# A change to a kernel

A Trainium2 kernel in raw Bass. Each change is traced through the code before it is run; then its result is given, and at the end why.

## The inputs

From the reference program:

~~~python
D_MODEL = 1024
BATCH = 1
SEQ = 1024
DEPTH = 1
HG_HEADS = 4
HG_DK = 128
HG_DV = 128
HG_WIDTH = HG_HEADS * HG_DK
HG_CHUNK = 64
DA_HEADS = 4
DA_HEAD = 64
DA_VDIM = 2 * DA_HEAD
DA_QK_WIDTH = DA_HEADS * 2 * DA_HEAD
DA_WIDTH = DA_HEADS * DA_VDIM
Q_BLOCK = 128
ROPE_THETA = 10000.0
N_GROUPS = 4
EXPERTS_PER_GROUP = 8
N_EXPERTS = N_GROUPS * EXPERTS_PER_GROUP
TOP_K = 2
D_FF_EXPERT = 512
MOE_BLOCK = 128
EPS = 1e-6
IN_COLS = 4 * HG_WIDTH + 2 * DA_QK_WIDTH + DA_WIDTH + 2 * D_MODEL
HEAD_DIM = 64
MIX_WIDTH = D_MODEL
A_HEADS = (MIX_WIDTH // 2) // HEAD_DIM
A_KV_HEADS = 2
A_GROUP = A_HEADS // A_KV_HEADS
B_HEADS = (MIX_WIDTH // 2) // HEAD_DIM
WINDOW = 128
BLOCK = 128
D_FF = 4 * D_MODEL
A_Q_W = A_HEADS * HEAD_DIM
A_KV_W = A_KV_HEADS * HEAD_DIM
B_W = B_HEADS * HEAD_DIM
IN_SPLITS = tuple(np.cumsum([A_Q_W, A_KV_W, A_KV_W, B_W, B_W, B_W]).tolist())
IN_WIDTH = A_Q_W + 2 * A_KV_W + 3 * B_W + B_HEADS
_drawn_inputs = setup_inputs
def setup_inputs(seed=0):
    out = dict(first_inputs(seed))
    for name, value in second_inputs(seed + 1).items():
        if name != "x":
            out[name + "_2"] = value
    return out
def setup_inputs(seed=0):
    import zlib
    import numpy as np
    out = dict(_drawn_inputs(seed))
    spreads = {}
    factors = {'hg_out_norm': 3.116,
     'b_router_group': 3.491,
     'attn_norm_g_2': 5.658,
     'q_norm_a_2': 8.0,
     'k_norm_a_2': 8.0,
     'sink_logits_2': 193.978,
     'q_norm_b_2': 8.0,
     'k_norm_b_2': 8.0,
     'mlp_norm_g_2': 3.506}
    for name, (base, spread) in spreads.items():
        noise = np.random.default_rng([zlib.crc32(name.encode()), seed]).standard_normal(out[name].shape)
        drawn = base * np.exp(spread * noise) if base else spread * noise
        out[name] = __import__('jax').numpy.asarray(drawn.astype(out[name].dtype))
    for name, factor in factors.items():
        out[name] = (out[name] * factor).astype(out[name].dtype)
    return out
~~~

## The kernel

This version passes the check below. Parts that the changes do not touch are left out, as marked.

~~~python
from contextlib import ExitStack
import math
import numpy as np
import concourse.bass as bass
import concourse.mybir as mybir
from concourse.alu_op_type import AluOpType as ALU
ACT = mybir.ActivationFunctionType
AX = mybir.AxisListType
F32, F32R, BF16, I32 = mybir.dt.float32, mybir.dt.float32r, mybir.dt.bfloat16, mybir.dt.int32
P = 128
S, D = 1024, 1024
NT, ND = S // P, D // P
# ... lines 13 to 15 left out
HG_H, HG_D, CHUNK = 4, 128, 64
NCH = S // CHUNK
DA_H, DA_D = 4, 64
# ... lines 19 to 21 left out
TOPK = 2
NBLK = (S * TOPK + NE * (P - 1)) // P
# ... lines 24 to 26 left out
HD, AH, AKV, BH = 64, 8, 2, 8
# ... lines 28 to 31 left out
def chain(eng, sem):
    n = [0]
    def done(ins):
        n[0] += 1
        ins.then_inc(sem, 1)
        return n[0]
    def then(ins):
        eng.wait_ge(sem, done(ins))
# ... lines 40 to 53 left out
class Env:
    def __init__(self, nc, ctx, dram):
# ... lines 56 to 59 left out
        self.pair = [ctx.enter_context(nc.psum_tensor(f"banks{i}", [P, 2 * N], F32)) for i in range(4)]
        self.bank = [self.pair[i // 2][:, i % 2 * N:i % 2 * N + N] for i in range(8)]
# ... lines 62 to 67 left out
        self.xres = at("xres", XRES, [P, NT, D])
        self.ident = at("ident", CONST, [P, P])
# ... lines 70 to 73 left out
    def sem(self, name):
        self.nsem += 1
        self.sems.append(self.nc.alloc_semaphore(name=f"{name}_{self.nsem}"))
        return self.sems[-1]
    def recycle_sems(self):
        self.nc.clear_and_free_semaphores([s for s in self.sems if s not in self.kept_sems])
        self.nc.all_engine_barrier()
        self.sems, self.kept_sems = self.kept_sems, []
class Prelude:
# ... lines 83 to 90 stand in the diff
        self.raw = [at(f"first_raw{i}", kb, [P, ND // 2, N]) for i, kb in enumerate(raw_kb)]
        self.hi, self.lo = at("first_hi", hi_kb, [P, ND, N], F32R), at("first_lo", lo_kb, [P, ND, N], F32R)
# ... lines 93 to 99 stand in the diff
        self.link = sem(link_name)
    def raw_of(self, k):
        return self.raw[k // 4][:, k % 4, :]
    def load_half(self, eng, i):
        src = self.w[4 * i * P:4 * (i + 1) * P, self.cols:self.cols + N].rearrange("(k p) c -> p k c", p=P)
# ... lines 105 to 119 stand in the diff
        return x[:, 4 * h:4 * h + 4, t * P:(t + 1) * P]
    def turned_part(self, t, h):
        return self.v.bank[self.bank(t, h)].rearrange("p (c t) -> p c t", c=4)
    def act_high(self, act, t):
        for h in range(2):
            act.wait_ge(self.turned, 2 * t + h + 1)
            act.activation(self.part(self.v.act_hi, t, h), self.turned_part(t, h), ACT.Copy).then_inc(self.act_hi_done, 1)
    def act_low(self, dve, t):
        for h in range(2):
            dve.wait_ge(self.act_hi_done, 2 * t + h + 1)
            dve.tensor_tensor(self.part(self.v.act_lo, t, h), self.turned_part(t, h), self.part(self.v.act_hi, t, h).bitcast(F32),
                              ALU.subtract).then_inc(self.act_lo_done, 1)
    def root(self, act, t):
# ... lines 133 to 150 stand in the diff
            if t >= 2:
                pe.wait_ge(self.act_lo_done, 2 * (t - 2) + h + 1)
            for c in range(4):
                k = 4 * h + c
                mm = pe.transpose(self.v.bank[self.bank(t, h)][:, c * P:(c + 1) * P], self.xs(t)[:, k * P:(k + 1) * P], self.v.ident[:, :])
            mm.then_inc(self.turned, 1)
    def multiply(self, pe, t):
        rows_ = slice(t * P, (t + 1) * P)
        hi, lo, out = self.v.act_hi, self.v.act_lo, self.v.bank[t % 2][:, :]
        pe.wait_ge(self.act_lo_done, 2 * t + 2)
        if t >= 2:
# ... lines 162 to 172 stand in the diff
        self.turn(pe, 0)
# ... lines 174 to 179 stand in the diff
        self.junk = v.mem.at("junk", FREE + 64, [P, D])
    def xs(self, t):
        return self.v.xres[:, t, :]
    def sync(self, sp):
# ... lines 184 to 191 stand in the diff
            rows_(t)
    def square(self, act, t):
        act.wait_ge(self.rows_in[t], 16)
        if t:
# ... lines 196 to 247 stand in the diff
            act.wait_ge(self.squared, t)
        if t >= self.XS:
# ... lines 250 to 296 stand in the diff
        self.first, self.last, self.b0 = first, last, b0
        self.after = None
        self.units = NT if kind == "nat" else 2 * (cols // P)
class Ring:
    def __init__(self, v):
        self.v = v
        self.landed = [v.sem(f"w_landed{i}") for i in range(RING)]
        self.hi_done, self.lo_done = v.sem("w_hi_done"), v.sem("w_lo_done")
# ... lines 305 to 308 left out
    def high_first(self, act):
        for i in range(RING):
            act.wait_ge(self.landed[i], 16)
            act.activation(self.v.w_hi[:, i, :], self.v.w_raw[:, i, :], ACT.Copy).then_inc(self.hi_done, 1)
    def low_first(self, pool):
        for i in range(RING):
            pool.wait_ge(self.hi_done, i + 1)
            pool.tensor_tensor(self.v.w_lo[:, i, :], self.v.w_raw[:, i, :], self.v.w_hi[:, i, :].bitcast(F32), ALU.subtract).then_inc(self.lo_done, 1)
# ... lines 317 to 319 left out
class LastColumns:
    XS = 4
    def __init__(self, v, w, gain, act, raw_kb, hi_kb, lo_kb, gain_kb, junk_kb, xs_kb, start, free, freed):
        at, sem = v.mem.at, v.sem
        self.v, self.w, self.gain, self.act, self.start, self.free, self.freed = v, w, gain, act, start, free, freed
        self.raw = at("last_raw", raw_kb, [P, ND, N])
        self.hi, self.lo = at("last_hi", hi_kb, [P, ND, N], F32R), at("last_lo", lo_kb, [P, ND, N], F32R)
        self.gain_b, self.junk = at("gain_b", gain_kb, [P, D]), at("junk", junk_kb, [P, D])
        self.xs = at("xs", xs_kb, [P, self.XS, D])
        small = CONST + 5.5
        self.ss, self.ms, self.rt, self.r, self.tmp = (at(f"last_r{i}", small + 0.0625 * i, [P, NT]) for i in range(5))
        self.landed, self.gain_in = [sem(f"last_landed{i}") for i in range(2)], sem("gain_in")
        self.hi_done, self.lo_done = sem("last_hi_done"), sem("last_lo_done")
        self.out_done, self.added, self.squared = sem("last_out"), sem("last_added"), sem("last_squared")
        self.ms_done, self.rt_done, self.xs_done, self.turned = sem("ms_done"), sem("rt_done"), sem("xs_done"), sem("turned")
    def load(self, sp):
# ... lines 336 to 340 left out
        sp.dma_start(self.gain_b[:, :], self.gain.broadcast_to([P, D])).then_inc(self.gain_in, 16)
    def high(self, act):
        for k in range(ND):
            act.wait_ge(self.landed[k // 4], 16)
            act.activation(self.hi[:, k, :], self.raw[:, k, :], ACT.Copy).then_inc(self.hi_done, 1)
    def low(self, pool):
        for k in range(ND):
            pool.wait_ge(self.hi_done, k + 1)
            pool.tensor_tensor(self.lo[:, k, :], self.raw[:, k, :], self.hi[:, k, :].bitcast(F32), ALU.subtract).then_inc(self.lo_done, 1)
    def multiply(self, pe, t):
        hi, lo = self.act
# ... lines 352 to 368 left out
    def square(self, act, t):
        act.wait_ge(self.added, t + 1)
        if t:
            act.wait_ge(self.squared, t)
        act.activation(self.junk[:, :], self.v.xres[:, t, :], ACT.Square, accum_out=self.ss[:, t:t + 1]).then_inc(self.squared, 1)
        act.wait_ge(self.ms_done, t + 1)
        act.activation(self.rt[:, t:t + 1], self.ms[:, t:t + 1], ACT.Sqrt).then_inc(self.rt_done, 1)
    def norm(self, dve, then, t):
        if t == 0:
            dve.wait_ge(self.gain_in, 16)
        c = slice(t, t + 1)
        dve.wait_ge(self.squared, t + 1)
        dve.tensor_scalar(self.ms[:, c], self.ss[:, c], 1.0 / D, EPS, ALU.mult, ALU.add).then_inc(self.ms_done, 1)
        dve.wait_ge(self.rt_done, t + 1)
        inverse_root(dve, then, self.r[:, c], self.ms[:, c], self.rt[:, c], self.tmp[:, c])
        if t >= self.XS:
            dve.wait_ge(self.turned, 2 * (t - self.XS + 1))
        dve.scalar_tensor_tensor(out=self.xs[:, t % self.XS, :], in0=self.v.xres[:, t, :], scalar=self.r[:, c], in1=self.gain_b[:, :],
                                 op0=ALU.mult, op1=ALU.mult).then_inc(self.xs_done, 1)
# ... lines 388 to 401 left out
def dense_stage(v, tiles, dve_program, act_steps=None, act_after=None, sp_before=None, sp_steps=None, sems=None, prelude=None, tail=None, ring=None, head=None):
    nc, sem = v.nc, v.sem
    started = RING if ring else 0
    ring = ring or Ring(v)
    landed, hi_done, lo_done, used = ring.landed, ring.hi_done, ring.lo_done, sem("w_used")
    ready, free = sems
    act_steps, sp_steps = act_steps or {}, sp_steps or {}
    turns = [(tile, range(tile.units), n) for n, tile in enumerate(tiles)]
    with nc.Block() as block:
# ... lines 411 to 440 left out
        def _(act):
            def high(act, i):
                cols = turns[i][0].cols
                act.wait_ge(landed[i % RING], arrived[i])
                if i >= RING:
                    act.wait_ge(*spent[i - RING])
                act.activation(v.w_hi[:, i % RING, :cols], v.w_raw[:, i % RING, :cols], ACT.Copy).then_inc(hi_done, 1)
# ... lines 448 to 461 left out
        def _(pool):
            def low(pool, i):
                cols = turns[i][0].cols
                pool.wait_ge(hi_done, i + 1)
                pool.tensor_tensor(v.w_lo[:, i % RING, :cols], v.w_raw[:, i % RING, :cols],
                                   v.w_hi[:, i % RING, :cols].bitcast(F32), ALU.subtract).then_inc(lo_done, 1)
# ... lines 468 to 483 left out
        def _(pe):
# ... lines 485 to 494 left out
            for i, (tile, units, n) in enumerate(turns):
# ... lines 496 to 498 left out
                hi, lo = tile.act
# ... lines 500 to 528 left out
class Heads:
    def __init__(self, v, name, dst, heads, at_kb):
        at, sem = v.mem.at, v.sem
# ... lines 532 to 534 left out
        self.rt = at(name + "_rt", at_kb + 2.25, [P, NT, heads])
# ... lines 536 to 538 left out
    def take(self, dve, then, bank, t, free):
        x = self.dst(t)
        src = bank.rearrange("p (h d) -> p h d", h=self.h)
        dve.tensor_copy(x, src).then_inc(free, 1)
# ... lines 543 to 549 left out
    def root(self, act):
        act.wait_ge(self.ms_done, 1)
        act.activation(self.rt[:, :, :], self.ss[:, :, :], ACT.Sqrt).then_inc(self.rt_done, 1)
# ... lines 553 to 555 left out
    def scale(self, dve, then, t, gain):
# ... lines 557 to 587 left out
class GateColumns:
    def __init__(self, v):
        at, sem = v.mem.at, v.sem
# ... lines 591 to 593 left out
        self.hi = [at(f"gate_hi{i}", RINGS + 8 + 4 * i, [P, ND, P], F32R) for i in range(2)]
        self.lo = [at(f"gate_lo{i}", RINGS + 16 + 4 * i, [P, ND, P], F32R) for i in range(2)]
        self.staged = at("gate_staged", CONST + 2, [P, 2, N])
        self.landed = [sem(f"gate_w_landed{i}") for i in range(2)]
        self.hi_done, self.lo_done = sem("gate_hi_done"), sem("gate_lo_done")
        self.ready, self.read = sem("gate_ready"), sem("gate_read")
        self.stored = [sem(f"gate_stored{i}") for i in range(2)]
        self.drop_to = 2 * HG_BLOCKS + 12
    def raw_of(self, b):
        return (self.raw[b % 2] if b else self.raw_first)[:, :, :]
# ... lines 604 to 615 left out
    def high(self, act, b):
        act.wait_ge(self.landed[b % 2], 16 * (b // 2 + 1))
        if b >= 2:
            act.wait_ge(self.ready, 2 * (b - 1))
        act.activation(self.hi[b % 2][:, :, :], self.raw_of(b), ACT.Copy).then_inc(self.hi_done, 1)
    def low(self, pool, b):
        pool.wait_ge(self.hi_done, b + 1)
        pool.tensor_tensor(self.lo[b % 2][:, :, :], self.raw_of(b), self.hi[b % 2][:, :, :].bitcast(F32), ALU.subtract).then_inc(self.lo_done, 1)
# ... lines 624 to 651 left out
def project1_stage(v):
    nc, at, sem, d = v.nc, v.mem.at, v.sem, v.d
# ... lines 654 to 664 left out
    SLOTS = 2
# ... lines 666 to 668 left out
    ready, free = sem("bank_ready"), sem("bank_free")
# ... lines 670 to 693 left out
    def rows_of(x):
# ... lines 695 to 718 left out
    def dve_program(dve):
        done, then = chain(dve, link)
        def copy(name, dst):
            for b in range(8):
                n = 8 * index[name] + b + 1
                dve.wait_ge(ready, n)
                dve.tensor_copy(dst(b), v.bank[b][:, :]).then_inc(free, 1)
        MEANWHILE = 4
        def norm(name, heads, gain, before, meanwhile=None):
            n = 8 * index[name]
            for t in range(NT) if n else ():
                dve.wait_ge(ready, n + t + 1)
                heads.take(dve, then, v.bank[t][:, :], t, free)
            dve.wait_ge(free, n + NT)
            for t in range(NT):
                heads.stat(dve, then, t)
            heads.mean(dve)
            heads.inverse(dve, then)
            for t in range(NT):
                heads.scale(dve, then, t, gains[:, gain, :])
                rotate(dve, done, then, heads.dst(t), cos[:, t, :], sin[:, t, :], rot, turned_in)
                dve.wait_ge(turned_in, before + t + 1)
                if meanwhile and t == MEANWHILE:
                    meanwhile()
# ... lines 743 to 750 left out
    dense_stage(v, tiles, dve_program, steps, act_after, sp_before=load_tables, sp_steps={len(tiles) - 1: [first_gate_weights]}, sems=(ready, free),
                head=FirstOfInput(v, ready, free, keep_dq))
def hgrn_stage(v):
    nc, at, sem, d = v.nc, v.mem.at, v.sem, v.d
# ... lines 755 to 768 left out
    ssum, root, inv, itmp = (at(f"o_{n}", small + 0.75 + 0.125 * i, [P, HG_H, NT]) for i, n in enumerate(("ssum", "root", "inv", "tmp")))
# ... lines 770 to 777 left out
    v.hg_kept, v.rows_in = sem("hg_kept"), sem("qk_rows_in")
# ... lines 779 to 781 left out
    def head(x, h):
# ... lines 783 to 787 left out
    with nc.Block() as block:
# ... lines 789 to 892 left out
        def _(dve):
            done, then = chain(dve, link)
# ... lines 895 to 933 left out
            def states(h, half):
                dve.wait_ge(u_done, 2 * h + half + 1)
                for c in range(8 * half, 8 * half + 8):
                    u = own_sum(c)
                    if c == 0:
                        if h:
                            dve.wait_ge(o_done, 2 * h)
                        ins = dve.tensor_copy(st[:, 0, :], u)
                    else:
                        dve.wait_ge(state_done, NCH * h + c)
                        ins = dve.scalar_tensor_tensor(out=st[:, c, :], in0=st[:, c - 1, :], scalar=dec[:, h % 2, c:c + 1], in1=u,
# ... lines 945 to 999 left out
        def _(pe):
            v.gate_matmuls = gates.matmuls(pe)
            done = [0]
# ... lines 1003 to 1062 left out
def diff_attention_stage(v):
    nc, at, sem, d = v.nc, v.mem.at, v.sem, v.d
# ... lines 1065 to 1077 left out
    ssum, root, itmp = (at(f"oda_{i}", small + 0.625 + 0.125 * i, [P, NT, DA_H]) for i in range(3))
# ... lines 1079 to 1089 left out
    weighed, weigh_read, squared = sem("weighed"), sem("weigh_read"), sem("squared")
# ... lines 1091 to 1108 left out
    with nc.Block() as block:
# ... lines 1110 to 1135 left out
        def _(act):
# ... lines 1137 to 1152 left out
            def out(p):
# ... lines 1154 to 1160 left out
                x, scale = out_of(p), inv[:, p % 4, 0:1]
# ... lines 1162 to 1210 left out
        def _(dve):
            done, then = chain(dve, link)
# ... lines 1213 to 1265 left out
        def _(pe):
# ... lines 1267 to 1305 left out
            def weigh(p):
                i, h = units[p]
                free_banks(p)
                if p:
                    pe.wait_ge(weigh_read, p)
                if h == 0:
                    pe.wait_ge(dv_in[i], 16)
                for j in range(i + 1):
                    mm = pe.matmul(out_of(p), aT[:, p % 2, j * P:(j + 1) * P], dv[:, j, h * P:(h + 1) * P],
                                   start=(j == 0), stop=(j == i))
                mm.then_inc(weighed, 1)
# ... lines 1317 to 1338 left out
def turn_rows(v, chunk, order=None, load=None, gains=None, scale=None):
    nc, sem = v.nc, v.sem
    order = order or [(t, h) for t in range(NT) for h in range(2)]
    turned, hi_done, lo_done = sem("turned"), sem("hi_done"), sem("lo_done")
    rows_in = [sem(f"turn_rows_in{t}") for t in range(NT)] if load else None
# ... lines 1344 to 1386 left out
def branch_stage(v):
    nc, at, sem, d = v.nc, v.mem.at, v.sem, v.d
# ... lines 1389 to 1402 left out
    ready, free, link = sem("bank_ready"), sem("bank_free"), sem("dve_link")
# ... lines 1404 to 1406 left out
    m_done, hi_done = sem("m_done"), sem("mix_hi_done")
# ... lines 1408 to 1434 left out
    def dve_program(dve):
        done, then = chain(dve, link)
# ... lines 1437 to 1459 left out
    lo_done = sem("mix_lo_done")
# ... lines 1461 to 1466 left out
    def low(dve, i):
        g, u = i // 4, i % 4
        dve.wait_ge(hi_done, i + 1)
        c, t = 2 * g + u % 2, slice(u // 2 * N, u // 2 * N + N)
        dve.tensor_tensor(v.mix_lo[:, c, t], m[:, i % 2, :], v.mix_hi[:, c, t].bitcast(F32), ALU.subtract).then_inc(lo_done, 1)
# ... lines 1472 to 1483 left out
def router_rows(v, last):
    at, sem, d = v.mem.at, v.sem, v.d
    XS = last.XS
# ... lines 1487 to 1533 left out
        _, then = chain(dve, link)
# ... lines 1535 to 1569 left out
EXPERT_TILES, EXPERT_COLS = 6, 4 * N
N_FIRST = NG + NE8 + NSLOT_BLK + NT + NBLK // 2 + P + NBLK + 2 * NE
def expert_memory(v):
    at, sem = v.mem.at, v.sem
# ... lines 1574 to 1586 left out
def router_stage(v):
    nc, at, sem, d = v.nc, v.mem.at, v.sem, v.d
# ... lines 1589 to 1598 left out
    ss, ms, rt, tmp = (at(f"r{i}", f + 30 + 0.125 * i, [P, NT]) for i in range(4))
    A = [at(f"route{i}", f + 31 + i, [P, NT * NE]) for i in range(12)]
    B = [at(f"small{i}", f + 43 + 0.25 * i, [P, NT * NE8]) for i in range(12)]
    cmp_ = at("cmp", f + 48, [P, NSLOT_BLK * NE])
    before = at("before", f + 57, [P, NT + 1, NE])
    v.e_w = at("e_w", CONST + 2, [P, TOPK, NT])
# ... lines 1605 to 1615 left out
    with nc.Block() as block:
# ... lines 1617 to 1633 left out
        def _(dve):
            done, then = chain(dve, link)
# ... lines 1636 to 1682 left out
            for t in range(NT):
                ins = dve.tensor_tensor(before[:, t + 1, :], before[:, t, :], A[3][:, t * NE:(t + 1) * NE], ALU.add)
# ... lines 1685 to 1728 left out
            y_row, past = A[0][:, 0:NBLK], A[3][:, 0:NBLK]
# ... lines 1730 to 1747 left out
def experts_stage(v):
    nc, at, sem, d = v.nc, v.mem.at, v.sem, v.d
    TILES, SLOTS, COLS = EXPERT_TILES, 4, EXPERT_COLS
    KD, KF = D // P, FF // P
    first_sem = len(v.sems)
    head = v.block2_head = FirstOfBlock2(v)
# ... lines 1754 to 1756 left out
    hi = [at(f"w_hi{s}", o + 8 * s, [P, COLS], F32R) for s in range(SLOTS)]
    lo = [at(f"w_lo{s}", o + 8 * (SLOTS + s), [P, COLS], F32R) for s in range(SLOTS)]
# ... lines 1759 to 1769 left out
    hi_done, lo_done, w_used = sem("w_hi_done"), sem("w_lo_done"), sem("w_used")
    x_in, y_out = [sem(f"x_in{i}") for i in range(2)], v.y_out
    idx_set, idx_seen, x_turned, x_hi, x_lo = (sem(n) for n in ("idx_set", "idx_seen", "x_turned", "x_hi", "x_lo"))
    silu_done, hid_done, h_turned, hidT_hi, hidT_lo, y_read = (sem(n) for n in ("silu_done", "hid_done", "h_turned", "hidT_hi", "hidT_lo", "y_read"))
    y_seen = sem("y_seen")
    PAIR = 2 * TILES
    def loops(eng):
        return eng.value_load(v.turns[0:1, 0:1], min_val=NE // 2 - 1, max_val=NBLK // 2 - 1)
    with nc.Block(no_gpsimd_drain=True) as block:
        @block.sync
        def _(sp):
            n_loops = loops(sp)
# ... lines 1782 to 1785 left out
            def block_loads(i, p, more):
                b = 2 * i + p
                e = expert(bass.ds(b, 1))
                for c in (6, 7):
                    sp.wait_ge(lo_done, PAIR * i + 6 * p + c - TILES + 1)
                    load(e, c, "w2")
                e = expert(bass.ds(b + 1, 1))
                for c in (8, 9):
                    sp.wait_ge(lo_done, PAIR * i + 6 * p + c - TILES + 1)
                    load(e, c, "w3")
                if more:
                    e = expert(bass.ds(b + 2, 1))
                    for c in (10, 11):
                        sp.wait_ge(lo_done, PAIR * i + 6 * p + c - TILES + 1)
# ... lines 1800 to 1805 left out
            for c in (10, 11):
                sp.wait_ge(lo_done, PAIR * n_loops + c - TILES + 1)
                load(e, c, "w2")
            head.load_half(sp, 1)
            head.load_gain(sp)
            sp.wait_ge(x_turned, 4 * n_loops + 4)
            head.load_half(sp, 0)
        @block.gpsimd
        def _(pool):
            n_loops = loops(pool)
            def index(j, slots, count):
                pool.tensor_copy(idx[j][:, :], slots).then_inc(idx_set, 1)
                pool.wait_ge(idx_set, count)
                pool.sem_inc(idx_seen, 1)
# ... lines 1820 to 1827 left out
            def block_rows(i, p, more, count):
                b = 2 * i + p
                if more:
                    pool.wait_ge(x_turned, 2 * b + 2)
                    pool.wait_ge(x_in[p], 16 * i + 16)
# ... lines 1833 to 1842 stand in the diff
                    block_rows(i, p, True, 4 * i + 2 * p + 3)
            for p in range(2):
                block_rows(n_loops, p, False, 4 * n_loops + p + 3)
            for p in range(2):
                pool.wait_ge(y_out[p], 16 * n_loops + 32)
        @block.scalar
        def _(act):
            n_loops = loops(act)
            def high(i, c):
                if c >= 5:
                    act.wait_ge(w_used, PAIR * i + c - SLOTS + 1)
                act.wait_ge(landed[c % TILES], 32 * i + 16 * (c // TILES) + 16)
                act.activation(hi[c % SLOTS][:, :], raw[c % TILES][:, :], ACT.Copy).then_inc(hi_done, 1)
            def x_high(p, count):
                for h in range(2):
                    act.wait_ge(x_turned, count + h + 1)
                    act.activation(xT[p][0][:, 4 * h:4 * h + 4, :], b_x[h].rearrange("p (k t) -> p k t", t=P), ACT.Copy).then_inc(x_hi, 1)
            def gate(n_used):
                act.wait_ge(w_used, n_used)
                act.activation(silu[:, :], b_h1[:, :], ACT.Silu).then_inc(silu_done, 1)
            def h_high(b):
                act.wait_ge(h_turned, b + 1)
                act.activation(hidT[0][:, :, :], b_hT[:, :].rearrange("p (k t) -> p k t", t=P), ACT.Copy).then_inc(hidT_hi, 1)
            def y_copy(p, i, n_used):
                act.wait_ge(w_used, n_used)
                act.wait_ge(y_out[p], 16 * i + 16)
                for h in range(2):
                    act.activation(y[p][:, h * N:(h + 1) * N], b_y[h][:, :], ACT.Copy).then_inc(y_read, 1)
            def plain_block(i, p, more):
                b, c = 2 * i + p, 6 * p
                high(i, c + 5)
                high(i, c + 6)
                high(i, c + 7)
                h_high(b)
                high(i, c + 8)
                high(i, c + 9)
                gate(PAIR * i + c + 6)
                high(i, c + 10)
                y_copy(p, i, PAIR * i + c + 8)
                if more:
                    x_high(p, 2 * b + 4)
            for c in range(2):
                act.wait_ge(landed[c], 16)
                act.activation(hi[c][:, :], raw[c][:, :], ACT.Copy).then_inc(hi_done, 1)
            x_high(0, 0)
            for c in range(2, 4):
                act.wait_ge(landed[c], 16)
                act.activation(hi[c][:, :], raw[c][:, :], ACT.Copy).then_inc(hi_done, 1)
            act.wait_ge(w_used, 1)
            act.wait_ge(landed[4], 16)
            act.activation(hi[0][:, :], raw[4][:, :], ACT.Copy).then_inc(hi_done, 1)
            gate(2)
            x_high(1, 2)
            with act.Fori(0, n_loops) as i:
                act.activation(warm[:, :], v.e_w[:, 0, :], ACT.Silu)
                for p in range(2):
                    plain_block(i, p, True)
            act.activation(warm[:, :], v.e_w[:, 0, :], ACT.Silu)
# ... lines 1901 to 1906 stand in the diff
            n_loops = loops(dve)
            def low(i, c):
                dve.wait_ge(hi_done, PAIR * i + c + 1)
                dve.tensor_tensor(lo[c % SLOTS][:, :], raw[c % TILES][:, :], hi[c % SLOTS][:, :].bitcast(F32), ALU.subtract).then_inc(lo_done, 1)
            def x_low(p, count):
                for h in range(2):
                    dve.wait_ge(x_hi, count + h + 1)
                    dve.tensor_tensor(xT[p][1][:, 4 * h:4 * h + 4, :], b_x[h].rearrange("p (k t) -> p k t", t=P),
                                      xT[p][0][:, 4 * h:4 * h + 4, :].bitcast(F32), ALU.subtract).then_inc(x_lo, 1)
            def times(b, n_used):
                dve.wait_ge(w_used, n_used)
                dve.wait_ge(silu_done, b + 1)
                dve.tensor_tensor(hid[:, :], silu[:, :], b_h3[:, :], ALU.mult).then_inc(hid_done, 1)
            def h_low(b):
                dve.wait_ge(hidT_hi, b + 1)
                dve.tensor_tensor(hidT[1][:, :, :], b_hT[:, :].rearrange("p (k t) -> p k t", t=P), hidT[0][:, :, :].bitcast(F32),
                                  ALU.subtract).then_inc(hidT_lo, 1)
            def plain_block(i, p, more):
                b, c = 2 * i + p, 6 * p
                low(i, c + 5)
                low(i, c + 6)
                times(b, PAIR * i + c + 4)
                low(i, c + 7)
                h_low(b)
                low(i, c + 8)
                low(i, c + 9)
                low(i, c + 10)
                if more:
                    x_low(p, 2 * b + 4)
            dve.sem_inc(hid_done, 1)
            dve.sem_inc(y_read, 2)
            for c in range(2):
                low(0, c)
            x_low(0, 0)
            for c in range(2, 4):
                low(0, c)
            low(0, 4)
            x_low(1, 2)
            with dve.Fori(0, n_loops) as i:
                for p in range(2):
                    plain_block(i, p, True)
            plain_block(n_loops, 0, False)
            b = 2 * n_loops + 1
# ... lines 1950 to 1955 stand in the diff
            def three(out, left, right, first, last):
                pe.matmul(out, left[0], right[0], start=first, stop=False)
                pe.matmul(out, left[0], right[1], start=False, stop=False)
                return pe.matmul(out, left[1], right[0], start=False, stop=last)
            def turn_x(p):
                rows_ = xg[p][:, :].rearrange("p (c k) -> p k c", k=KD)
                for h in range(2):
                    for k in range(4 * h, 4 * h + 4):
                        mm = pe.transpose(b_x[h][:, k % 4 * P:(k % 4 + 1) * P], rows_[:, k, :], v.ident[:, :])
                    mm.then_inc(x_turned, 1)
            def up(i, c, p, bank):
                half = c % 2
                pe.wait_ge(lo_done, PAIR * i + c + 1)
                for k in range(KD // 2):
                    cols, kk = slice(k * N, (k + 1) * N), half * KD // 2 + k
                    mm = three(bank[:, :], [x[:, kk, :] for x in xT[p]], [w[c % SLOTS][:, cols] for w in (hi, lo)], kk == 0, kk == KD - 1)
                mm.then_inc(w_used, 1)
            def turn_h(b):
                pe.wait_ge(hid_done, b + 2)
                rows_ = hid[:, :].rearrange("p (c k) -> p k c", k=KF)
                for k in range(KF):
                    mm = pe.transpose(b_hT[:, k * P:(k + 1) * P], rows_[:, k, :], v.ident[:, :])
                mm.then_inc(h_turned, 1)
            def down(i, c):
                half = c % 2
                pe.wait_ge(lo_done, PAIR * i + c + 1)
# ... lines 1982 to 1985 left out
                mm.then_inc(w_used, 1)
            def plain_block(i, p, turn):
# ... lines 1988 to 2000 left out
                pe.wait_ge(y_read, 2 * b + 2)
# ... lines 2002 to 2026 left out
    v.qa = at("qa", FREE, [P, NT, QA_W])
# ... lines 2028 to 2034 left out
def project2_stage(v):
    nc, at, sem, d = v.nc, v.mem.at, v.sem, v.d
# ... lines 2037 to 2044 left out
    gains = at("gains2", CONST + 3, [P, 4, HD])
# ... lines 2046 to 2050 left out
    heads = {"kva": heads_of("ka", lambda t: v.kvf[:, t, 0:AKV * HD].rearrange(plain, d=HD), AKV),
             "qa": heads_of("qa", lambda t: v.qa[:, t, :].rearrange(plain, d=HD), AH),
             "qb": heads_of("qb", lambda t: v.qb[:, t, :, 0:HD], BH),
             "kb": heads_of("kb", lambda t: v.kb[:, t, :, 0:HD], BH)}
    head = v.block2_head
    ready, free, link, tables = head.ready, head.free, sem("dve_link"), sem("tables")
    saved = sem("xres_saved")
    e_arg, e_done, u_set, ln_done = sem("e_arg"), sem("e_done"), sem("u_set"), sem("ln_done")
    def load_tables(sp):
        for i, name in enumerate(("k_norm_a_2", "q_norm_a_2", "q_norm_b_2", "k_norm_b_2")):
            sp.dma_start(gains[:, i, :], d[name].broadcast_to([P, HD])).then_inc(tables, 16)
        sp.dma_start(bias[:, :], d["b_forget_2"].broadcast_to([P, BH])).then_inc(tables, 16)
    def save_xres(sp):
        sp.wait_ge(head.added, NT)
        sp.dma_start(d["xres"].rearrange("(t p) c -> p t c", p=P), v.xres[:, :, :]).then_inc(saved, 16)
    def forget_exp(act):
        act.wait_ge(e_arg, 1)
        act.activation(e[:, :, :], e[:, :, :], ACT.Exp).then_inc(e_done, 1)
    def forget_ln(act):
        act.wait_ge(u_set, 1)
        act.activation(z[:, :, :], u[:, :, :], ACT.Ln).then_inc(ln_done, 1)
# ... lines 2072 to 2079 stand in the diff
        dve.wait_ge(tables, 80)
        for i in (1, 2):
            then(dve.tensor_scalar(gains[:, i, :], gains[:, i, :], HD ** -0.5, None, ALU.mult))
        dve.wait_ge(free, NT)
        for t in range(NT):
            heads["qa"].stat(dve, then, t)
        heads["qa"].mean(dve)
# ... lines 2087 to 2097 left out
        then(dve.scalar_tensor_tensor(out=dif[:, :, :], in0=u[:, :, :], scalar=-1.0, in1=e[:, :, :], op0=ALU.add, op1=ALU.subtract))
# ... lines 2099 to 2101 left out
        then(dve.tensor_tensor(corr[:, :, :], corr[:, :, :], z[:, :, :], ALU.subtract))
        then(dve.tensor_tensor(v.log_f[:, :, :], v.log_f[:, :, :], corr[:, :, :], ALU.add))
        for i, name in ((1, "qa"), (0, "kva"), (2, "qb"), (3, "kb")):
# ... lines 2105 to 2128 left out
    dense_stage(v, tiles, dve_program, steps, sp_before=load_tables, sp_steps={RING: [save_xres]}, sems=(ready, free), head=head)
# ... lines 2130 to 2141 left out
def attention2_stage(v):
    nc, at, sem, d = v.nc, v.mem.at, v.sem, v.d
# ... lines 2144 to 2177 left out
    weighed, weigh_read = sem("weighed"), sem("weigh_read")
# ... lines 2179 to 2189 left out
    TOP, BOTTOM = slice(0, HD), slice(HD, 2 * HD)
    with nc.Block() as block:
# ... lines 2192 to 2243 left out
        def _(dve):
            done, then = chain(dve, link)
            def prepare(t, step):
                for b, bank in enumerate((LOW, HIGH)):
# ... lines 2248 to 2250 left out
                    if step == 0:
                        lo, hi = q_both[t % 2][BOTTOM, heads, :], q_both[t % 2][TOP, heads, :]
                    elif step == 1:
                        lo, hi = k_both[TOP, heads, tile(t)], k_hi[TOP, heads, tile(t)]
# ... lines 2255 to 2285 left out
            own = v.bank[7][:, 0:NT * BH].rearrange("p (t h) -> p t h", h=BH)
# ... lines 2287 to 2303 left out
            for p, u in enumerate(units):
                dve.wait_ge(scored, p + 1)
                s, q = p % 4, probs[:, p % 3, :]
                if u.window:
# ... lines 2308 to 2312 left out
                    for a in range(HALF):
                        c = slice(a * u.keys, (a + 1) * u.keys)
                        ins = dve.tensor_tensor_reduce(q[:, c], v.pair[p % 2][:, c], alibi[u.g][:, a, 2 * P - u.keys:], 1.0, -3.0e38,
# ... lines 2316 to 2334 left out
        def _(pe):
# ... lines 2336 to 2389 left out
            def weigh(p):
                u = units[p]
                free_banks(p)
                if p >= 2:
                    pe.wait_ge(weigh_read, p - 1)
                for c, j, a, first, last in u.blocks:
                    if u.window:
                        vals = v.kvf[:, j, AKV * HD:2 * AKV * HD]
                    else:
                        vals = v.vb[:, j, u.h // 2 * P:(u.h // 2 + 1) * P]
                    mm = pe.matmul(v.bank[6 + p % 2][:, a * P:(a + 1) * P], aT[:, p % 2, c:c + P], vals, start=first, stop=last)
                mm.then_inc(weighed, 1)
# ... lines 2402 to 2422 left out
    sem, d = v.sem, v.d
# ... lines 2424 to 2427 left out
    ready, free, x_in = sem("bank_ready"), sem("bank_free"), sem("x_in")
# ... lines 2429 to 2440 left out
def mlp_rows(v, last, ready):
    sem = v.sem
    hi_done, lo_done, link = sem("act_hi_done"), sem("act_lo_done"), sem("dve_link")
# ... lines 2444 to 2452 left out
    def scalar(act):
        def high(t):
            for h in range(2):
                act.wait_ge(last.turned, 2 * t + h + 1)
                act.activation(part(v.act_hi, t, h), bank(t, h), ACT.Copy).then_inc(hi_done, 1)
# ... lines 2458 to 2468 left out
    def vector(dve):
        _, then = chain(dve, link)
        def low(t):
            for h in range(2):
                dve.wait_ge(hi_done, 2 * t + h + 1)
                dve.tensor_tensor(part(v.act_lo, t, h), bank(t, h), part(v.act_hi, t, h).bitcast(F32), ALU.subtract).then_inc(lo_done, 1)
# ... lines 2475 to 2498 left out
def mlp_stage(v):
    nc, at, sem, d = v.nc, v.mem.at, v.sem, v.d
    hid = v.mlp_hid
    SLOTS = 7
# ... lines 2503 to 2505 left out
    ready, free = sem("bank_ready"), sem("bank_free")
    squared, hi_done, lo_done, stored = sem("squared"), sem("hid_hi_done"), sem("hid_lo_done"), sem("stored")
# ... lines 2508 to 2510 left out
    def up_part(c, g):
        def run(act):
# ... lines 2513 to 2518 left out
            def high(u):
                i = 16 * c + 8 * g + u
                k, t = place(i)
                act.wait_ge(squared, i + 1)
                act.activation(hid[0][:, k, t], sq[:, i % SLOTS, :], ACT.Copy).then_inc(hi_done, 1)
# ... lines 2524 to 2536 left out
    def dve_program(dve):
        def low(i):
            k, t = place(i)
            dve.wait_ge(hi_done, i + 1)
            dve.tensor_tensor(hid[1][:, k, t], sq[:, i % SLOTS, :], hid[0][:, k, t].bitcast(F32), ALU.subtract).then_inc(lo_done, 1)
# ... lines 2542 to 2632 left out
        elif name not in ("hg_lb",) and a.shape[0] == 1:
# ... lines 2634 to 2648 left out
~~~

## The check

Each version is built for the chip and then run in the instruction-level simulator with its race detector on. The run must end, and the outputs must be finite and agree with the reference within bounds. A version can fail by a data race, a semaphore race, a deadlock, NaN or inf, wrong values, a read of memory that it has not written, or a refusal by the build. The simulator fills memory that was never written with NaN and refuses most reads of bytes that still belong to an earlier tile. The race detector takes semaphore waits and drains, with what follows from them, as order. Queue order serves between TensorE's matmuls and transposes, except in the row-tile case below; on another engine it does not order a compute instruction's write after an earlier compute instruction's read, whatever the distance. It also counts as data races, when nothing orders them, two engines on one PSUM bank and 32-partition quadrant, reads included; two matmuls from different row tiles of one tiling mode into one bank and quadrant; and two Pool instructions in which different Q7 cores both read or both write the same 16 partitions, the cores being counted from each operand's start partition. A wait on an engine's compute instruction covers its earlier compute instructions. Most reads of SBUF or PSUM bytes last written under another tensor's name are refused, padding included.

## Change 1, to the kernel above

~~~diff
--- before.py
+++ after.py
@@ -83,8 +83,7 @@
     def __init__(self, sync, scalar, vector, tensor, ready):
         self.sync, self.scalar, self.vector, self.tensor, self.ready = sync, scalar, vector, tensor, ready
 class FirstColumns:
-    OWN = ND // 2
-    BETWEEN = 2
+    BETWEEN = 3
     def __init__(self, v, w, cols, gain, raw_kb, hi_kb, lo_kb, gain_kb, small_kb, ready, free, link_name):
         at, sem = v.mem.at, v.sem
         self.v, self.w, self.gain, self.cols, self.ready, self.free = v, w, gain, cols, ready, free
@@ -93,7 +92,7 @@
         self.gain_b = at("gain_b", gain_kb, [P, D])
         self.ss, self.ms, self.rt, self.r, self.tmp = (at(f"first_r{i}", small_kb + 0.0625 * i, [P, NT]) for i in range(5))
         self.landed, self.gain_in = [sem(f"first_landed{i}") for i in range(2)], sem("gain_in")
-        self.hi_done, self.own_low, self.pool_low = sem("first_hi_done"), sem("first_own_low"), sem("first_pool_low")
+        self.hi_done, self.lo_done = sem("first_hi_done"), sem("first_lo_done")
         self.rows_in = [sem(f"rows_in{t}") for t in range(NT)]
         self.squared, self.ms_done, self.rt_done, self.xs_done = sem("squared"), sem("ms_done"), sem("rt_done"), sem("xs_done")
         self.turned, self.act_hi_done, self.act_lo_done = sem("turned"), sem("act_hi_done"), sem("act_lo_done")
@@ -105,15 +104,16 @@
         eng.dma_start(self.raw[i][:, :, :], src).then_inc(self.landed[i], 16)
     def load_gain(self, eng):
         eng.dma_start(self.gain_b[:, :], self.gain.broadcast_to([P, D])).then_inc(self.gain_in, 16)
-    def high(self, act):
-        for k in range(ND):
+    def high(self, act, ks):
+        for k in ks:
             act.wait_ge(self.landed[k // 4], 16)
             act.activation(self.hi[:, k, :], self.raw_of(k), ACT.Copy).then_inc(self.hi_done, 1)
-    def low(self, eng, own):
-        done = self.own_low if own else self.pool_low
-        for k in range(self.OWN) if own else range(self.OWN, ND):
-            eng.wait_ge(self.hi_done, k + 1)
-            eng.tensor_tensor(self.lo[:, k, :], self.raw_of(k), self.hi[:, k, :].bitcast(F32), ALU.subtract).then_inc(done, 1)
+    def low(self, dve, ks):
+        for k in ks:
+            dve.wait_ge(self.hi_done, k + 1)
+            dve.tensor_tensor(self.lo[:, k, :], self.raw_of(k), self.hi[:, k, :].bitcast(F32), ALU.subtract).then_inc(self.lo_done, 1)
+    def root_table(self, act):
+        act.activation(self.rt[:, 0:1], self.v.ident[:, 0:1], ACT.Sqrt)
     def bank(self, t, h):
         return 2 + 2 * (t % 2) + h
     def part(self, x, t, h):
@@ -133,18 +133,18 @@
         act.wait_ge(self.ms_done, t + 1)
         act.activation(self.rt[:, t:t + 1], self.ms[:, t:t + 1], ACT.Sqrt).then_inc(self.rt_done, 1)
     def norm(self, dve, then, t, xs):
-        if t == 0:
-            dve.wait_ge(self.gain_in, 16)
         c = slice(t, t + 1)
         dve.wait_ge(self.squared, t + 1)
         dve.tensor_scalar(self.ms[:, c], self.ss[:, c], 1.0 / D, EPS, ALU.mult, ALU.add).then_inc(self.ms_done, 1)
         dve.wait_ge(self.rt_done, t + 1)
         inverse_root(dve, then, self.r[:, c], self.ms[:, c], self.rt[:, c], self.tmp[:, c])
+        if t == 0:
+            dve.wait_ge(self.gain_in, 16)
         dve.scalar_tensor_tensor(out=xs, in0=self.v.xres[:, t, :], scalar=self.r[:, c], in1=self.gain_b[:, :],
                                  op0=ALU.mult, op1=ALU.mult).then_inc(self.xs_done, 1)
-    def take(self, dve, t):
-        dve.wait_ge(self.ready, t + 1)
-        self.copy(dve, t).then_inc(self.free, 1)
+    def take(self, eng, t):
+        eng.wait_ge(self.ready, t + 1)
+        self.copy(eng, t).then_inc(self.free, 1)
     def turn(self, pe, t):
         pe.wait_ge(self.xs_done, t + 1)
         for h in range(2):
@@ -162,11 +162,11 @@
             pe.wait_ge(self.free, t - 1)
         for k in range(ND):
             if t == 0:
-                pe.wait_ge(self.own_low if k < self.OWN else self.pool_low, k % self.OWN + 1)
+                pe.wait_ge(self.lo_done, k + 1)
             pe.matmul(out, hi[:, k, rows_], self.hi[:, k, :], start=(k == 0), stop=False)
             pe.matmul(out, hi[:, k, rows_], self.lo[:, k, :], start=False, stop=False)
             mm = pe.matmul(out, lo[:, k, rows_], self.hi[:, k, :], start=False, stop=(k == ND - 1))
-            if k == self.BETWEEN and t + 1 < NT:
+            if k == (self.BETWEEN if t else self.BETWEEN_FIRST) and t + 1 < NT:
                 self.turn(pe, t + 1)
         mm.then_inc(self.ready, 1)
     def tensor(self, pe):
@@ -174,6 +174,7 @@
         for t in range(NT):
             self.multiply(pe, t)
 class FirstOfInput(FirstColumns):
+    BETWEEN_FIRST = ND - 1
     def __init__(self, v, ready, free, copy):
         super().__init__(v, v.d["w_in"], COL["dq"], v.d["norm_mix"], (FREE, FREE + 8), FREE + 16, FREE + 32, FREE + 72, CONST + 7, ready, free, "input_link")
         self.copy = copy
@@ -184,8 +185,8 @@
         def rows_(t):
             sp.dma_start(self.v.xres[:, t, :], self.v.d["x"][t * P:(t + 1) * P, :]).then_inc(self.rows_in[t], 16)
         rows_(0)
+        self.load_gain(sp)
         self.load_half(sp, 0)
-        self.load_gain(sp)
         rows_(1)
         self.load_half(sp, 1)
         for t in range(2, NT):
@@ -196,52 +197,55 @@
             act.wait_ge(self.squared, t)
         act.activation(self.junk[:, :], self.v.xres[:, t, :], ACT.Square, accum_out=self.ss[:, t:t + 1]).then_inc(self.squared, 1)
     def scalar(self, act):
+        self.root_table(act)
         self.square(act, 0)
         self.root(act, 0)
-        self.high(act)
-        for t in range(NT):
+        self.high(act, range(ND // 2))
+        self.act_high(act, 0)
+        self.square(act, 1)
+        self.high(act, range(ND // 2, ND))
+        self.root(act, 1)
+        for t in range(1, NT):
             if t + 1 < NT:
                 self.square(act, t + 1)
                 self.root(act, t + 1)
             self.act_high(act, t)
     def gpsimd(self, pool):
-        self.low(pool, False)
+        pass
     def vector(self, dve):
         _, then = chain(dve, self.link)
         self.norm(dve, then, 0, self.xs(0))
-        self.low(dve, True)
-        for t in range(NT):
+        self.low(dve, range(ND // 2))
+        self.act_low(dve, 0)
+        self.low(dve, range(ND // 2, ND))
+        self.norm(dve, then, 1, self.xs(1))
+        for t in range(1, NT):
             if t + 1 < NT:
                 self.norm(dve, then, t + 1, self.xs(t + 1))
             self.act_low(dve, t)
-            if t:
-                self.take(dve, t - 1)
+            self.take(dve, t - 1)
         self.take(dve, NT - 1)
 class FirstOfBlock2(FirstColumns):
-    XS, SLOTS = 3, 3
+    XS, SLOTS, BETWEEN_FIRST = 3, 3, FirstColumns.BETWEEN
     def __init__(self, v):
         super().__init__(v, v.d["w_in_2"], COL2["qa"], v.d["attn_norm_g_2"], (RINGS, FREE + 64), FREE + 16, FREE + 32, FREE + 72, CONST + 5.5,
                          v.sem("bank_ready"), v.sem("bank_free"), "block2_link")
         at = v.mem.at
         self.xs_ = at("xs", FREE + 48, [P, self.XS, D])
         self.y = [at(f"y_rows{i}", kb, [P, TOPK, D]) for i, kb in enumerate((RINGS + 8, RINGS + 16, FREE + 64))]
-        self.weighed, self.first_added, self.added = v.sem("weighed"), v.sem("first_added"), v.sem("added")
+        self.added, self.second_in = v.sem("added"), v.sem("second_row_in")
     def xs(self, t):
         return self.xs_[:, t % self.XS, :]
     def y_row(self, t, k):
         return self.y[t % self.SLOTS][:, k, :]
     def sync(self, sp):
         rows_of = self.v.d["y"].rearrange("(k t p) c -> t p k c", p=P, t=NT)
-        for t in range(NT):
+        for k in range(TOPK):
+            sp.dma_start(self.y_row(0, k), rows_of[0, :, k, :]).then_inc((self.rows_in[0], self.second_in)[k], 16)
+        for t in range(1, NT):
             if t >= self.SLOTS:
                 sp.wait_ge(self.added, t - self.SLOTS + 1)
-            elif t == 2:
-                sp.wait_ge(self.pool_low, ND - self.OWN)
             sp.dma_start(self.y[t % self.SLOTS][:, :, :], rows_of[t, :, 0:TOPK, :]).then_inc(self.rows_in[t], 16)
-        sp.wait_ge(self.own_low, self.OWN)
-    def weigh(self, act, t):
-        act.wait_ge(self.rows_in[t], 16)
-        act.activation(self.y_row(t, 0), self.y_row(t, 0), ACT.Copy, scale=self.v.e_w[:, 0, t:t + 1]).then_inc(self.weighed, 1)
     def square(self, act, t):
         act.wait_ge(self.added, t + 1)
         if t:
@@ -250,47 +254,39 @@
             act.wait_ge(self.turned, 2 * (t - self.XS + 1))
         act.activation(self.xs(t), self.v.xres[:, t, :], ACT.Square, accum_out=self.ss[:, t:t + 1]).then_inc(self.squared, 1)
     def scalar(self, act):
-        self.high(act)
+        self.root_table(act)
         self.square(act, 0)
         self.root(act, 0)
-        self.weigh(act, 2)
         for t in range(NT):
             if t + 1 < NT:
                 self.square(act, t + 1)
+            self.act_high(act, t)
+            if t + 1 < NT:
                 self.root(act, t + 1)
-            if t + 3 < NT:
-                self.weigh(act, t + 3)
-            self.act_high(act, t)
+            if t:
+                self.take(act, t - 1)
+        self.take(act, NT - 1)
     def gpsimd(self, pool):
-        self.low(pool, False)
-        for t in range(2, NT):
-            pool.wait_ge(self.weighed, t - 1)
-            x = self.v.xres[:, t, :]
-            pool.tensor_tensor(x, x, self.y_row(t, 0), ALU.add).then_inc(self.first_added, 1)
+        pass
     def vector(self, dve):
         _, then = chain(dve, self.link)
         def add(t):
             x = self.v.xres[:, t, :]
-            dve.wait_ge(self.rows_in[t], 16)
-            if t < 2:
-                then(dve.scalar_tensor_tensor(out=x, in0=self.y_row(t, 0), scalar=self.v.e_w[:, 0, t:t + 1], in1=x, op0=ALU.mult, op1=ALU.add))
-            else:
-                dve.wait_ge(self.first_added, t - 1)
-            dve.scalar_tensor_tensor(out=x, in0=self.y_row(t, 1), scalar=self.v.e_w[:, 1, t:t + 1], in1=x,
-                                     op0=ALU.mult, op1=ALU.add).then_inc(self.added, 1)
-        self.low(dve, True)
+            for k in range(TOPK):
+                dve.wait_ge(self.second_in if t == 0 and k else self.rows_in[t], 16)
+                ins = dve.scalar_tensor_tensor(out=x, in0=self.y_row(t, k), scalar=self.v.e_w[:, k, t:t + 1], in1=x, op0=ALU.mult, op1=ALU.add)
+                if k == 0:
+                    then(ins)
+            ins.then_inc(self.added, 1)
         add(0)
+        self.norm(dve, then, 0, self.xs(0))
         add(1)
-        self.norm(dve, then, 0, self.xs(0))
         for t in range(NT):
+            self.act_low(dve, t)
             if t + 1 < NT:
                 self.norm(dve, then, t + 1, self.xs(t + 1))
             if t + 2 < NT:
                 add(t + 2)
-            self.act_low(dve, t)
-            if t:
-                self.take(dve, t - 1)
-        self.take(dve, NT - 1)
 class Tile:
     def __init__(self, kind, parts, cols, act, k, first, last, b0=0):
         self.kind, self.parts, self.cols, self.act, self.k = kind, parts, cols, act, k
@@ -1833,10 +1829,11 @@
                     index(p, v.slots[:, bass.ds(b + 2, 1), :].rearrange("p o c -> p (o c)"), count)
                     gather(p)
                     count = count + 1
-                pool.wait_ge(y_read, 2 * b + 4)
                 pool.wait_ge(y_out[p], 16 * i + 16)
                 pool.sem_inc(y_seen, 1)
                 index(2 + p, v.slots[:, bass.ds(b, 1), :].rearrange("p o c -> p (o c)"), count)
+                pool.wait_ge(y_read, 2 * b + 4)
+                pool.sem_inc(y_seen, 1)
                 scatter(p)
             with pool.Fori(0, n_loops) as i:
                 for p in range(2):
@@ -1901,6 +1898,8 @@
             plain_block(n_loops, 0, False)
             high(n_loops, 11)
             h_high(2 * n_loops + 1)
+            act.wait_ge(w_used, PAIR * n_loops + 10)
+            head.high(act, range(ND))
             y_copy(1, n_loops, PAIR * n_loops + 12)
         @block.vector
         def _(dve):
@@ -1950,6 +1949,8 @@
             times(b, PAIR * n_loops + 10)
             low(n_loops, 11)
             h_low(b)
+            dve.wait_ge(w_used, PAIR * n_loops + 12)
+            head.low(dve, range(ND))
         @block.tensor
         def _(pe):
             n_loops = loops(pe)
@@ -2072,8 +2073,9 @@
     steps = {8 + 2: [forget_exp], 8 + 3: [forget_ln]}
     for name, h in heads.items():
         steps.setdefault(8 * index[name] + (4 if name == "kva" else 6), []).append(h.root)
-    def keep_qa(dve, t):
-        return dve.tensor_copy(v.qa[:, t, :].rearrange("p (a g d) -> p g a d", g=AKV, d=HD), v.bank[t % 2].rearrange("p (g a d) -> p g a d", g=AKV, d=HD))
+    def keep_qa(act, t):
+        return act.activation(v.qa[:, t, :].rearrange("p (a g d) -> p g a d", g=AKV, d=HD), v.bank[t % 2].rearrange("p (g a d) -> p g a d", g=AKV, d=HD),
+                              ACT.Copy)
     head.copy = keep_qa
     def dve_program(dve):
         done, then = chain(dve, link)
~~~

### Trace

1. The diff in order:
   - `FirstColumns`: `OWN` goes and `BETWEEN` is 3. `own_low` and `pool_low` merge into `lo_done`. `high` and `low` take a range. `root_table` writes `rt[:, 0:1]` from `ident[:, 0:1]`.
   - `norm` waits for the gain later. `take` accepts any engine. `multiply` waits on `lo_done` and picks its transpose point.
   - `FirstOfInput`: gain loads earlier, the ACT and DVE orders are new, Pool is empty.
   - `FirstOfBlock2`: `second_in` is added; `weighed` and `first_added` go. DVE does both adds, ACT does `take`, and two waits leave `sync`.
   - Experts Pool: the `y_read` wait moves, with a second `y_seen` increment.
   - Experts ACT and DVE: `head.high` and `head.low` run at the tail.
   - `keep_qa` becomes an ACT Copy from banks 0 and 1.

2. Does `root_table` race with `root(act, 0)` on `rt[:, 0]`? `square(0)` follows it on ACT and increments `squared`. DVE waits `squared, 1` before `ms_done`, and ACT waits `ms_done, 1`. A wait on an engine's compute instruction covers its earlier compute instructions, so the two writes are ordered. The input is an identity of zeros and ones, so Sqrt is finite. `ident` is filled in lines left out. The printed `turn` reads it with only `xs_done` and `act_lo_done` waits, which points to it being ready before the block, but the start of the PE program is left out. This stays a small residue for the first stage.

3. `lo_done` is incremented by DVE alone, once per k, eight in all. PE waits `lo_done, k + 1` for k = 0..7. `low` waits `hi_done, k + 1`, which ACT increments in k order. No other source meets these waits.

4. `BETWEEN_FIRST = ND - 1` puts `turn(1)` after matmul k = 7 of t = 0. The `mm` in `turn` is its own local, so `mm.then_inc(self.ready, 1)` still marks the product's last matmul. `turn(1)` writes banks 4 and 5, the product bank 0. Each accumulation group keeps its own bank.

5. `FirstOfInput` by hand.
   - ACT: square 0, root 0, high 0..3, act_high 0, square 1, high 4..7, root 1, then square 2, root 2, act_high 1.
   - DVE: norm 0, low 0..3, act_low 0, low 4..7, norm 1, then norm 2, act_low 1, take 0.
   - PE: turn 0 (`xs_done` 1), product 0 (`act_lo_done` 2, `lo_done` 1..8), turn 1 (`xs_done` 2), product 1 (`act_lo_done` 4) with turn 2 inside.
   - norm 1 needs `squared` 2 and `rt_done` 2; both come from ACT without PE's product 0. act_high 1 needs `turned` 4, which follows `xs_done` 2. At t = 7, take 6 then take 7 need `ready` 7 and 8, and product 7 needs `free` 6, given by take 5. No cycle appears.

6. `FirstOfBlock2` by hand.
   - ACT t = 0: square 1 (`added` 2), act_high 0 (`turned` 2), root 1 (`ms_done` 2). DVE does add 0, norm 0, add 1, act_low 0, norm 1, add 2. `added` 2 precedes act_low 0, so nothing closes on itself.
   - t = 1: square 2 needs `added` 3, given after norm 1. act_high 1 needs turn 1, inside product 0 at k = 3. root 2, then take 0 with `ready` 1.
   - t = 3: square 4 needs `turned` 4; act_high 3 needs turn 3 inside product 2, which needs `free` 1 from take 0.
   - t = 7: act_high 7, take 6, take 7. Product 7 needs `free` 6, from take 5 at t = 6. It runs out.

7. `y_row(0, 0)` and `y_row(0, 1)` arrive by separate DMAs on `rows_in[0]` and `second_in`, each waited to 16. For t >= 1 one DMA fills both rows. A slot is refilled after `added >= t - 2`. The first add ends with `then(ins)`, so the second reads x in order. As the Trainium skill's "VectorE: DVE Perf Modes" states, the pipeline flush does not make such a read safe, and here the semaphore does.

8. The removed `sync` waits guarded raw halves. Row slot 2 at `FREE + 64` is raw half 1, and the ring's raw tiles may lie at `RINGS`. Both halves are now consumed by `head.high` and `head.low` in the experts block, whose end precedes these DMAs. The guard is no longer needed.

9. Is `free` a semaphore race, now that ACT increments it 1..8 and DVE later? `dve_program` has `dve.wait_ge(free, NT)` before `stat` and before every printed later take. So DVE's increments follow all eight of ACT's, and PE's waits up to 6 in `multiply` can be met only by ACT. The same wait orders ACT's writes of `v.qa` before DVE's reads.

10. `keep_qa` on ACT reads PSUM fp32 and writes SBUF fp32 with equal [P, 2, 4, 64] shapes, which is legal for ScalarE. PE refills bank t % 2 after `free >= t - 1`, which covers take t - 2. In the turn banks, ACT reads first, DVE waits `act_hi_done`, and PE returns after `act_lo_done`. No two engines share a bank there.

11. Do the early `head.hi` (`FREE + 16`..`FREE + 32`) and `head.lo` (`FREE + 32`..`FREE + 48`) overwrite live expert tiles? `o` and the placement of `raw` are left out.
    - ACT waits `w_used >= 12n + 10`. PE had `lo_done >= 12n + 10` by then, so raw tiles of c <= 9, their hi/lo slots 0 and 1, and both `xT` have been consumed.
    - DVE waits `12n + 12`, after all matmul tiles, their raw reads and `hidT`.
    - These values suit `head.hi` lying over slots of tiles 8 and 9, and `head.lo` over slots of tiles 10 and 11. That is an inference. `y[p]` is still live later, and its place is not printed.

12. Deadlock in that tail? `head.high` needs both landed halves. SP loads half 1 after its `lo_done` waits and half 0 after `x_turned >= 4n + 4`, which the last turned block supplies. `h_high` and `high(n, 11)` come earlier on ACT, so PE can finish down tiles 10 and 11. Their `y_read >= 2b + 2` wait is met by block 2n's `y_copy`. `head.low` needs only `hi_done` and `w_used`. The final `y_copy` then lets Pool scatter.

13. Pool: `y_out` is waited before `index(2 + p, ...)` rewrites the index that the older scatter read. `y_read >= 2b + 4` still precedes `scatter(p)`: 2 initially plus 2 per block through b. `y_seen` now rises by two per block; no printed line waits on it, though the bodies at 1820 to 1827 are left out.

14. The head's semaphores are made after `first_sem = len(v.sems)`. `head.landed`, `ready` and `free` already outlived the block, and `hi_done` and `lo_done` come from the same constructor. The lines that set `kept_sems` are left out.

15. No printed line yields a fault. The riskiest new access is ACT's write of `head.hi` in the experts block; `act.wait_ge(w_used, PAIR * n_loops + 10)` closes it under the placement that fits. The second risk is the early read of `ident`. The forecast is a pass; should an unseen placement disagree, a data race would be met first.

Verdict before the run: it passes the check (chance of passing: 83 in 100).

### Result

The version passed the check. It also gave the right result on a Trainium2 chip.

## Why change 1 passed

A near version failed with a semaphore race:

~~~text
SemaphoreRace: DVE (I-10979) waits for semaphore $182 rows_in0_193 >= 16, which can be met by SP (I-10622) (incremented it to 16) and also by SP (I-10623) (incremented it to 32): on hardware the wait may pass after either.
~~~

From that version to this one:

~~~diff
--- before.py
+++ after.py
@@ -234,5 +234,5 @@
         self.xs_ = at("xs", FREE + 48, [P, self.XS, D])
         self.y = [at(f"y_rows{i}", kb, [P, TOPK, D]) for i, kb in enumerate((RINGS + 8, RINGS + 16, FREE + 64))]
-        self.added = v.sem("added")
+        self.added, self.second_in = v.sem("added"), v.sem("second_row_in")
     def xs(self, t):
         return self.xs_[:, t % self.XS, :]
@@ -242,5 +242,5 @@
         rows_of = self.v.d["y"].rearrange("(k t p) c -> t p k c", p=P, t=NT)
         for k in range(TOPK):
-            sp.dma_start(self.y_row(0, k), rows_of[0, :, k, :]).then_inc(self.rows_in[0], 16)
+            sp.dma_start(self.y_row(0, k), rows_of[0, :, k, :]).then_inc((self.rows_in[0], self.second_in)[k], 16)
         for t in range(1, NT):
             if t >= self.SLOTS:
@@ -274,5 +274,5 @@
             x = self.v.xres[:, t, :]
             for k in range(TOPK):
-                dve.wait_ge(self.rows_in[t], 16 * (k + 1 if t == 0 else 1))
+                dve.wait_ge(self.second_in if t == 0 and k else self.rows_in[t], 16)
                 ins = dve.scalar_tensor_tensor(out=x, in0=self.y_row(t, k), scalar=self.v.e_w[:, k, t:t + 1], in1=x, op0=ALU.mult, op1=ALU.add)
                 if k == 0:
@@ -1834,4 +1834,5 @@
                 index(2 + p, v.slots[:, bass.ds(b, 1), :].rearrange("p o c -> p (o c)"), count)
                 pool.wait_ge(y_read, 2 * b + 4)
+                pool.sem_inc(y_seen, 1)
                 scatter(p)
             with pool.Fori(0, n_loops) as i:
~~~

The easiest place to break was row 0 of the second block. Its two halves now arrive by two DMAs from SP, and DVE uses each as it lands. The passing line gives each its own semaphore: `.then_inc((self.rows_in[0], self.second_in)[k], 16)`. DVE then waits `self.second_in if t == 0 and k else self.rows_in[t]` for 16. Each wait has one DMA that can meet it. The passing version also adds a second `pool.sem_inc(y_seen, 1)` in the experts block; the message does not name that semaphore, and what the line is for is not shown by this run.

The near version sent both increments to `self.rows_in[0]` and waited `16 * (k + 1 if t == 0 else 1)`, so 16 and then 32. The message names that wait: DVE (I-10979) on `rows_in0_193 >= 16`, met by SP (I-10622) or SP (I-10623). The instructions are likely the k = 0 add's wait and the two row DMAs.

The deciding rule comes from the message and from the Trainium skill's "DMA: Bandwidth & Descriptors". A DMA's 16 is the sum of increments from engines that finish independently. Two DMAs in flight on one semaphore can reach 16 before the first has landed, and being issued in order from SP does not order their completion. With the near version the first add could thus read part of `y_row(0, 0)` too early on a chip (not run). For t >= 1 one DMA fills both rows, so one semaphore suffices.

The trace in hindsight. The forecast was right. Step 7 decided it: separate DMAs "on `rows_in[0]` and `second_in`, each waited to 16". It stated the arrangement without the danger of a shared count, and step 15 ranked other accesses as riskier. Recounted: product 7 waits `free` 6, the count that take 5 gives; `square` 4 waits `turned` 4; `y_read` reaches 2 + 2(b + 1) = 2b + 4; tiles 8 to 11 modulo 6 are slots 2 to 5. Step 2 (`ident`), step 11 (placement of `raw` and `y`), step 13 (`y_seen`) and step 14 (`kept_sems`) rested on left-out lines or inference. The simulator pass means no fault was detected there in this build, and the chip run gave the right result, but neither shows the unseen placement itself.

To carry over. When one load is split into two DMAs in flight together so that a consumer can start on the first part, check that each wait for a part has its own semaphore, since a shared count of 16 can be made of increments from both.
